# A change to a kernel

A Trainium2 kernel in raw Bass. Each change is traced through the code before it is run; then its result is given, and at the end why.

## The inputs

From the reference program:

~~~python
D_MODEL = 1024
BATCH = 1
SEQ = 256
DEPTH = 1
SSM_WIDTH = D_MODEL // 2
SSM_GROUP = 16
SSM_GROUPS = SSM_WIDTH // SSM_GROUP
SSM_STATE = 64
DT_MIN = 1e-3
DT_MAX = 1e-1
ATTN_HEADS = 8
HEAD_DIM = 64
ATTN_WIDTH = ATTN_HEADS * HEAD_DIM
MOBA_BLOCK = 256
MOBA_TOPK = 3
Q_CHUNK = 64
ROPE_THETA = 500000.0
ROT_DIM = HEAD_DIM // 4
IN_WIDTH = SSM_WIDTH + 3 * ATTN_WIDTH + 2 * D_MODEL
N_EXPERTS = 32
TOP_K = 4
D_FF = D_MODEL
SWIGLU_LIMIT = 7.0
SWIGLU_ALPHA = 1.702
EXPERT_ROWS = 256
RMS_EPS = 1e-5
kernel_name = 'hybrid_s5_moba_moe_block'
_drawn_inputs = setup_inputs
def setup_inputs(seed: int = 0) -> dict:
    key = jax.random.key(seed)
    ks = jax.random.split(key, 32)
    f32 = jnp.float32
    L, D, G, P, C = DEPTH, D_MODEL, SSM_GROUPS, SSM_STATE, SSM_GROUP
    def nrm(k, shape, scale):
        return jax.random.normal(k, shape, f32) * scale
    u01 = jax.random.uniform(ks[8], (L, G), f32)
    return {
        'x': nrm(ks[0], (BATCH, SEQ, D), 1.0),
        'c': nrm(ks[1], (BATCH, D), 1.0),
        'w_ada': nrm(ks[2], (L, D, 6 * D), D ** -0.5),
        'b_ada': nrm(ks[3], (L, 6 * D), 0.01),
        'g_mix': 1.0 + nrm(ks[4], (L, D), 0.01),
        'w_in': nrm(ks[5], (L, D, IN_WIDTH), D ** -0.5),
        'ssm_a_re': -0.5 + nrm(ks[6], (L, G, P), 0.01),
        'ssm_a_im': math.pi * jnp.arange(P, dtype=f32) + nrm(ks[7], (L, G, P), 0.01),
        'ssm_log_dt': math.log(DT_MIN) + u01 * (math.log(DT_MAX) - math.log(DT_MIN)),
        'ssm_b_re': nrm(ks[9], (L, G, P, C), (2 * C) ** -0.5),
        'ssm_b_im': nrm(ks[10], (L, G, P, C), (2 * C) ** -0.5),
        'ssm_c_re': nrm(ks[11], (L, G, C, P), (2 * P) ** -0.5),
        'ssm_c_im': nrm(ks[12], (L, G, C, P), (2 * P) ** -0.5),
        'ssm_d': nrm(ks[13], (L, SSM_WIDTH), 1.0),
        'w_glu': nrm(ks[14], (L, SSM_WIDTH, 2 * D), SSM_WIDTH ** -0.5),
        'w_attn_o': nrm(ks[15], (L, ATTN_WIDTH, D), ATTN_WIDTH ** -0.5),
        'w_out': nrm(ks[16], (L, D, D), D ** -0.5),
        'g_ffn': 1.0 + nrm(ks[17], (L, D), 0.01),
        'w_router': nrm(ks[18], (L, D, N_EXPERTS), D ** -0.5),
        'b_router': nrm(ks[19], (L, N_EXPERTS), 0.01),
        'w_gu': nrm(ks[20], (L, N_EXPERTS, D, 2 * D_FF), D ** -0.5),
        'b_gu': nrm(ks[21], (L, N_EXPERTS, 2 * D_FF), 0.01),
        'w_down': nrm(ks[22], (L, N_EXPERTS, D_FF, D), D_FF ** -0.5),
        'b_down': nrm(ks[23], (L, N_EXPERTS, D), 0.01),
        'g_final': 1.0 + nrm(ks[24], (D,), 0.01),
    }
def setup_inputs(seed=0):
    import zlib
    import numpy as np
    out = dict(_drawn_inputs(seed))
    spreads = {}
    factors = {'g_mix': 6.193,
     'ssm_a_re': 64.0,
     'ssm_log_dt': 20.947,
     'ssm_b_re': 22.472,
     'ssm_b_im': 32.195,
     'ssm_c_re': 25.152,
     'ssm_c_im': 22.018,
     'b_gu': 40.565,
     'b_down': 56.534,
     'g_final': 33.396,
     'ssm_a_im': 5.989,
     'g_ffn': 6.719,
     'b_router': 6.316}
    for name, (base, spread) in spreads.items():
        noise = np.random.default_rng([zlib.crc32(name.encode()), seed]).standard_normal(out[name].shape)
        drawn = base * np.exp(spread * noise) if base else spread * noise
        out[name] = jnp.asarray(drawn.astype(out[name].dtype))
    for name, factor in factors.items():
        out[name] = (out[name] * factor).astype(out[name].dtype)
    return out
~~~

## The kernel

This version passes the check below. Parts that the changes do not touch are left out, as marked.

~~~python
from contextlib import ExitStack
import numpy as np
import concourse.bass as bass
from concourse import mybir
F32 = mybir.dt.float32
I32 = mybir.dt.int32
ALU = mybir.AluOpType
ACT = mybir.ActivationFunctionType
AX = mybir.AxisListType
P = 128
D = 1024
T = 256
TT = T // P
KD = D // P
W = D // 2
KW = W // P
HEADS, HD = 8, 64
G, N, C = 32, 64, 16
ST = G * N // P
EXPERTS, TOPK = 32, 4
CAP = 64
OVER = 15
ITEMS = EXPERTS + OVER
# ... lines 24 to 32 left out
C_ID, C_COS, C_SIN, C_ROT, C_TRI, C_CAUSAL = 0, 128, 384, 640, 768, 896
# ... lines 34 to 36 left out
R_C, R_GMIX, R_GFFN, R_ADA, R_D, R_ALL = 0, 8, 16, 24, 72, 76
SH1, SC1, GT1, SH2, SC2, GT2 = (8 * j for j in range(6))
# ... lines 39 to 65 left out
def build(nc, x, c, w_ada, b_ada, g_mix, w_in, a_re, a_im, log_dt, b_re, b_im, c_re, c_im, ssm_d,
# ... lines 67 to 79 left out
    cols = sb("cols", [P, R_ALL])
    mod = sb("mod", [P, 6 * KD])
    scale1 = sb("scale1", [P, KD])
    scale2 = sb("scale2", [P, KD])
# ... lines 84 to 86 left out
    ident = cst[:, C_ID:C_ID + P]
    zone = sb("zone", [P, 19456])
# ... lines 89 to 95 left out
    uT = cut(KW * T).rearrange("p (m t) -> p m t", m=KW)
    qT = cut(KW * T).rearrange("p (m t) -> p m t", m=KW)
    kT = cut(KW * T).rearrange("p (m t) -> p m t", m=KW)
    oT = cut(KW * T).rearrange("p (m t) -> p m t", m=KW)
    v_tok = cut(TT * W).rearrange("p (i n) -> p i n", i=TT)
    gaT = xn_tok[:, :, :].rearrange("p i d -> p (i d)").rearrange("p (m t) -> p m t", m=KD)
    gbT = cut(KD * T).rearrange("p (m t) -> p m t", m=KD)
    z = cut(4 * 512).rearrange("p (b r n) -> p b r n", b=2, r=2)
    BT = cut(2 * KW * P).rearrange("p (r m n) -> p r m n", r=2, m=KW)
    CT = cut(2 * KW * P).rearrange("p (r m n) -> p r m n", r=2, m=KW)
    gates = z.rearrange("p b r n -> p (b r n)")
    gate_mix, gate_ffn = gates[:, 0:D], gates[:, D:2 * D]
# ... lines 108 to 114 stand in the diff
    mergedT = esin.rearrange("p s t -> p (s t)")[:, 0:2048].rearrange("p (m t) -> p m t", m=KD)
    ybT = esin.rearrange("p s t -> p (s t)")[:, 2048:4096].rearrange("p (m t) -> p m t", m=KD)
# ... lines 117 to 122 left out
    b_in = kT.rearrange("p m t -> p (m t)")[:, 0:512].rearrange("p (r s c) -> p r s c", r=2, s=ST)
    c_in = oT.rearrange("p m t -> p (m t)")[:, 0:512].rearrange("p (r m n) -> p r m n", r=2, m=KW)
    sprow = gbT.rearrange("p m t -> p (m t)")[0:ST, :].rearrange("p (j n) -> p j n", n=P)
# ... lines 126 to 130 left out
    acc = cut(TT * D).rearrange("p (i n) -> p i n", i=TT)
# ... lines 132 to 135 left out
    ysb = cut(D // 2)
    pickw = cut(2 * TT * P).rearrange("p (i h n) -> p i h n", i=TT, h=2)
# ... lines 138 to 160 left out
    ps = ctx.enter_context(nc.psum_tensor("ps", [P, 8, 512], F32))
    arrived = [sem(f"arrived{s}") for s in range(SLOTS)]
    w_used = sem("w_used")
# ... lines 164 to 174 left out
    S = {n: sem(n) for n in names}
    def linker(eng, s):
        count = [0]
        def link(ins):
            count[0] += 1
            ins.then_inc(s, 1)
            eng.wait_ge(s, count[0])
# ... lines 182 to 190 left out
    def double(eng, link, n, scratch):
        w = min(ST, 512 // n)
        for s in range(0, ST, w):
            shape = [P, w, n - 1]
            cn, sn = (e[:, s:s + w, n:n + 1].to_broadcast(shape) for e in (ecos, esin))
# ... lines 196 to 202 left out
            link(eng.tensor_tensor(esin[:, s:s + w, n + 1:2 * n], t0, t1, ALU.add))
    def kp(w):
# ... lines 205 to 218 stand in the diff
    def slot(n, k):
        return ring[:, n % SLOTS, :].rearrange("p (k n) -> p k n", k=k)
    with nc.Block() as block:
        @block.sync
        def _(sp):
            sp.dma_start(rows[R_C:R_C + KD, :], c.rearrange("a (k p) -> (a k) p", p=P)).then_inc(S["rows_in"], 16)
            sp.dma_start(rows[R_GMIX:R_GMIX + KD, :], g_mix.rearrange("a (k p) -> (a k) p", p=P)).then_inc(S["rows_in"], 16)
            sp.dma_start(rows[R_GFFN:R_GFFN + KD, :], g_ffn.rearrange("a (k p) -> (a k) p", p=P)).then_inc(S["rows_in"], 16)
            sp.dma_start(rows[R_ADA:R_ADA + 6 * KD, :], b_ada.rearrange("a (k p) -> (a k) p", p=P)).then_inc(S["rows_in"], 16)
            sp.dma_start(rows[R_D:R_D + KW, :], ssm_d.rearrange("a (k p) -> (a k) p", p=P)).then_inc(S["rows_in"], 16)
            sp.dma_start(ident, const[:, C_ID:C_ID + P]).then_inc(S["ident_in"], 16)
            for n, src in enumerate(pieces):
                if n >= SLOTS:
                    sp.wait_ge(w_used, n - SLOTS + 1)
# ... lines 233 to 238 stand in the diff
                gu = w_gu[0, bass.ds(e, 1)].rearrange("e (k p) n -> p (e k) n", p=P)
                dn = w_down[0, bass.ds(e, 1)].rearrange("e (k p) n -> p (e k) n", p=P)
                for j in range(SLOTS):
                    sp.wait_ge(w_used, item * SLOTS + (PRE + j - SLOTS + 1))
                    src = gu[:, j:j + 1, :] if j < GU_PIECES else dn[:, 2 * (j - GU_PIECES):2 * (j - GU_PIECES) + 2, :]
                    sp.dma_start(slot(PRE + j, src.shape[1]), src).then_inc(arrived[slot_of[j]], 16)
            with sp.Fori(0, EXPERTS) as i:
                expert_load(i, i)
            sp.wait_ge(S["item_sb"], 4)
            count = sp.value_load(icnt[0:1, 0:1], min_val=EXPERTS, max_val=ITEMS)
            with sp.If(count > EXPERTS):
                with sp.Fori(EXPERTS, ITEMS) as i:
                    with sp.If(i < count):
                        expert_load(i, sp.value_load(itab[0:1, bass.ds(i, 1)], min_val=0, max_val=EXPERTS - 1))
            for i in range(TT):
                sp.wait_ge(S["fin_out"], i + 1)
                sp.dma_start(out[0, P * i:P * i + P, :], x_tok[:, i, :]).then_inc(S["out_stored"], 16)
            sp.wait_ge(S["out_stored"], 16 * TT)
        @block.tensor
        def _(pe):
            mm = nc.tensor.matmul
            def take(n):
                pe.wait_ge(arrived[n % SLOTS], 16 * (n // SLOTS + 1))
            pe.wait_ge(S["rows_in"], 80)
# ... lines 263 to 297 stand in the diff
                if h == 0:
                    if g < 2:
                        pe.wait_ge(S["h_sb"], KD)
                    else:
                        pe.wait_ge(S["proj_sb"], g - 1)
                for kk in range(4):
                    k = 4 * h + kk
                    if g == 3:
                        for i in range(TT):
                            last = mm(ps[:, b + i, :], hT[:, k, P * i:P * i + P], w[:, kk, :], start=(k == 0), stop=(k == KD - 1))
                    else:
                        for m in range(4):
                            last = mm(ps[:, b + m // 2, (m % 2) * T:(m % 2) * T + T], w[:, kk, P * m:P * m + P], hT[:, k, :],
                                      start=(k == 0 and m % 2 == 0), stop=(k == KD - 1), skip_group_check=True)
                last.then_inc(w_used, 1)
            def b_u(j):
                if j == 0:
                    pe.wait_ge(S["proj_sb"], 3)
                    pe.wait_ge(S["rot_read"], 2)
                else:
                    pe.wait_ge(S["bu_read"], j)
                for q in range(2):
                    s = 2 * j + q
                    a = 32 * (s % 4)
                    for r in range(2):
                        last = mm(ps[:, 4 + q, T * r:T * r + T], BT[a:a + 32, r, s // 4, :], uT[a:a + 32, s // 4, :],
                                  start=True, stop=True, skip_group_check=True)
                last.then_inc(S["bu_up"], 1)
# ... lines 326 to 332 stand in the diff
                    s = 2 * j + q
                    m, a = s // 4, 32 * (s % 4)
                    for r in range(2):
                        last = mm(ps[a:a + 32, 6, (m % 2) * T:(m % 2) * T + T], CT[:, r, m, a:a + 32],
                                  xs[:, j % 2, r, T * q:T * q + T], start=(r == 0), stop=(r == 1), skip_group_check=True)
                last.then_inc(S["xs_read"], 1)
            def b_and_c():
                pe.wait_ge(S["Bblk_set"], 1)
                pe.wait_ge(S["sprm_sb"], 1)
                for r in range(2):
                    for m in range(KW):
# ... lines 344 to 346 left out
                for r in range(2):
                    pe.wait_ge(S[f"Cblk{r}_set"], 1)
                    if r == 1:
                        pe.wait_ge(S["BT_sb"], 1)
# ... lines 351 to 354 left out
            def rotate(src, n):
                pe.wait_ge(S["proj_sb"], 1 + n)
# ... lines 357 to 362 left out
                for m in range(KW):
                    last = mm(ps[:, 4 + m // 2, (m % 2) * T:(m % 2) * T + T], cst[:, C_ROT:C_ROT + P], src[:, m, :],
                              start=True, stop=True, skip_group_check=True)
                last.then_inc(S["rot_up"], 1)
# ... lines 367 to 373 stand in the diff
                mm(ps[:, 7, 0:P], qT[a:a + HD, m, 0:P], kT[a:a + HD, m, 0:P], start=True, stop=True, skip_group_check=True)
                mm(ps[:, 7, P:3 * P], qT[a:a + HD, m, P:T], kT[a:a + HD, m, :], start=True, stop=True,
                   skip_group_check=True).then_inc(S["sc_up"], 1)
            def weigh(h):
                a = HD * (h % 2)
                pe.wait_ge(S["probs"], h + 1)
                for j in range(3):
                    last = nc.tensor.transpose(ps[:, 7, P * j:P * j + P], prob[:, P * j:P * j + P], ident)
                last.then_inc(S["probsT_up"], 1)
                pe.wait_ge(S["probsT_sb"], h + 1)
                mm(ps[a:a + HD, 7, 0:T], v_tok[:, 0, HD * h:HD * h + HD], probT[:, 0:T], start=True, stop=False,
                   skip_group_check=True)
                mm(ps[a:a + HD, 7, P:T], v_tok[:, 1, HD * h:HD * h + HD], probT[:, T:3 * P], start=False, stop=True,
                   skip_group_check=True).then_inc(S["o_up"], 1)
            for n in range(16):
# ... lines 389 to 392 left out
                    b_and_c()
                if n == 2:
# ... lines 395 to 444 stand in the diff
            def router(i):
                pe.wait_ge(S["x1"], 1)
                pe.wait_ge(S["late_in"], 80)
                pe.wait_ge(S["h2_sb"], KD * (i + 1))
                for k in range(KD):
                    for h in range(2):
                        a = P * i + CAP * h
                        last = mm(ps[CAP * h:CAP * h + CAP, 4 + i, 0:EXPERTS], hT[:, k, a:a + CAP], wr[:, k, :],
                                  start=(k == 0), stop=(k == KD - 1), skip_group_check=True)
# ... lines 454 to 464 stand in the diff
                    for kk in range(2):
                        k = 2 * n + kk
                        for h in range(2):
                            last = mm(ps[:, 4 + 2 * i + h, :], mergedT[:, k, P * i:P * i + P], w[:, kk, 512 * h:512 * h + 512],
                                      start=(k == 0), stop=(k == KD - 1))
                    if i == TT - 1:
                        last.then_inc(w_used, 1)
# ... lines 472 to 486 left out
            mm(ps[0:EXPERTS, 6, 0:1], sel[:, 1, :], ones[:, 0:1], start=False, stop=True, skip_group_check=True).then_inc(S["pos_up"], 1)
# ... lines 488 to 493 left out
            mm(ps[0:EXPERTS, 6, 1:2], cst[0:EXPERTS, C_TRI32:C_TRI32 + EXPERTS], chunk[:, 3:4], start=True, stop=True,
               skip_group_check=True)
            mm(ps[0:1, 6, 2:3], ones[0:EXPERTS, 0:1], chunk[:, 3:4], start=True, stop=True,
               skip_group_check=True).then_inc(S["cum_up"], 1)
            pe.wait_ge(S["rT_sb"], 1)
            pe.wait_ge(S["hot_set"], 1)
            for i in range(TT):
                for a in (0, CAP):
                    t = P * i + a
                    mm(ps[a:a + CAP, 4, 48 * i:48 * i + ITEMS], rowT[:, 0, t:t + CAP], hot[:, 0, 0:ITEMS], start=True, stop=False,
                       skip_group_check=True)
                    mm(ps[a:a + CAP, 4, 48 * i:48 * i + ITEMS], ones[:, 0:CAP], hot[:, 1, 0:ITEMS], start=False, stop=True,
                       skip_group_check=True)
                    mm(ps[a:a + CAP, 5, 48 * i:48 * i + ITEMS], rowT[:, 1, t:t + CAP], hot[:, 0, 0:ITEMS], start=True, stop=True,
                       skip_group_check=True)
            mm(ps[0:1, 6, 8:8 + ITEMS], cst[:, C_E:C_E + 1], hot[:, 0, 0:ITEMS], start=True, stop=True,
               skip_group_check=True).then_inc(S["item_up"], 1)
            def gather():
                for f in range(KD):
                    for i in range(TT):
                        for c in range(3):
                            last = mm(ps[:, 2, CAP * f:CAP * f + CAP], xpart[:, c, i, P * f:P * f + P], pick[:, i, :],
                                      start=(i == 0 and c == 0), stop=(i == TT - 1 and c == 2), skip_group_check=True)
                last.then_inc(S["hg_up"], 1)
# ... lines 518 to 524 stand in the diff
                pe.wait_ge(S["pickw_set"], i + 1)
                for t in range(TT):
# ... lines 527 to 540 stand in the diff
                for b in range(2):
                    for h in range(2):
                        mm(ps[CAP * h:CAP * h + CAP, b, :], hotb, bgu_rows[:, D * b + 512 * h:D * b + 512 * h + 512],
                           start=True, stop=False, skip_group_check=True)
                pe.wait_ge(S["hg_sb"], i + 1)
                for j in range(GU_PIECES):
                    pe.wait_ge(arrived[slot_of[j]], i * 16 + 16 * (round_of[j] + 1))
                    w = slot(PRE + j, 1)
                    for b in range(2):
                        for h in range(2):
                            last = mm(ps[CAP * h:CAP * h + CAP, b, :], hg[:, j, :],
                                      w[:, 0, D * b + 512 * h:D * b + 512 * h + 512],
                                      start=False, stop=(j == GU_PIECES - 1), skip_group_check=True)
                    last.then_inc(w_used, 1)
# ... lines 555 to 565 left out
                for j in range(DN_PIECES):
# ... lines 567 to 573 left out
                    last.then_inc(w_used, 1)
# ... lines 575 to 582 left out
        def _(act):
# ... lines 584 to 588 left out
            nc.scalar.activation(cond[:, :], cols[:, R_C:R_C + KD], ACT.Sigmoid).then_inc(S["cond_half"], 1)
# ... lines 590 to 598 left out
            for i in range(TT):
                link(nc.scalar.activation(hT[:, 4 * i:4 * i + 4, :].rearrange("p k t -> p (k t)"), x_tok[:, i, :], ACT.Square,
# ... lines 601 to 612 stand in the diff
            for k in range(KD // 2, KD):
                nc.scalar.activation(hT[:, k, :], ps[:, k // 2, (k % 2) * T:(k % 2) * T + T], ACT.Identity,
                                     bias=mod[:, SH1 + k:SH1 + k + 1], scale=scale1[:, k:k + 1]).then_inc(S["h_sb"], 1)
            def head(h):
                act.wait_ge(S["negmax"], h + 1)
                for j, (a, b) in enumerate(((0, P), (P, 3 * P))):
# ... lines 619 to 622 left out
                nc.scalar.copy(probT[:, :], ps[:, 7, 0:3 * P]).then_inc(S["probsT_sb"], 1)
                act.wait_ge(S["o_up"], h + 1)
# ... lines 625 to 631 stand in the diff
                    act.wait_ge(S["BT_up"], 1)
                    nc.scalar.copy(BT[:, :, :, :].rearrange("p r m n -> p (r m n)"), ps[:, 6:8, :].rearrange("p b n -> p (b n)")).then_inc(S["BT_sb"], 1)
                    for r in range(2):
# ... lines 635 to 657 stand in the diff
            act.wait_ge(S["zeroed"], 1)
            act.dma_start(bgu_rows[0:EXPERTS, :], b_gu[0]).then_inc(S["late_in"], 16)
            act.dma_start(bdn_rows[0:EXPERTS, :], b_down[0]).then_inc(S["late_in"], 16)
            act.dma_start(gfin, g_final.rearrange("(a d) -> a d", a=1).to_broadcast([P, D])).then_inc(S["late_in"], 16)
            for i in range(TT):
# ... lines 663 to 665 left out
                nc.scalar.activation(stat[:, 1, i:i + 1], stat[:, 0, i:i + 1], ACT.Sqrt, bias=stat[:, 3, 0:1], scale=1.0 / D).then_inc(S["sq2"], 1)
                act.wait_ge(S["x2T_up"], i + 1)
                for k in range(i * KD // 2, KD):
                    nc.scalar.activation(hT[:, k, P * i:P * i + P], ps[:, 2 * i + k // 4, P * (k % 4):P * (k % 4) + P], ACT.Identity,
                                         bias=mod[:, SH2 + k:SH2 + k + 1], scale=scale2[:, k:k + 1]).then_inc(S["h2_sb"], 1)
                nc.scalar.copy(xpart[:, 0, i], xn_tok[:, i, :]).then_inc(S["xh_set"], 1)
            for i in range(TT):
# ... lines 673 to 675 left out
                nc.scalar.copy(xpart[:, 1, i], gate_rest[:, i, :]).then_inc(S["xm_set"], 1)
            act.wait_ge(S["rT_up"], 1)
            act.wait_ge(S["zeroed"], 1)
            nc.scalar.copy(rowT[0:EXPERTS, :, :].rearrange("p j t -> p (j t)"), ps[0:EXPERTS, 3, :]).then_inc(S["rT_sb"], 1)
# ... lines 680 to 686 stand in the diff
                nc.scalar.activation(sig, gate, ACT.Sigmoid, scale=ALPHA).then_inc(S["sig_set"], 1)
                combine_copies(i)
                act.wait_ge(S["actT_up"], i + 1)
                nc.scalar.copy(actT.rearrange("p j h s -> p (j h s)"), ps[:, 4, :]).then_inc(S["actT_sb"], 1)
                act.wait_ge(w_used, i * SLOTS + (PRE + SLOTS))
                nc.scalar.copy(ysb, ps[:, 3, :]).then_inc(S["y_sb"], 1)
            with act.Fori(0, EXPERTS) as i:
                item(i)
            with act.If(count > EXPERTS):
                with act.Fori(EXPERTS, ITEMS) as i:
                    with act.If(i < count):
                        item(i)
            combine_copies(count)
            for i in range(TT):
# ... lines 701 to 704 left out
                nc.scalar.activation(stat[:, 1, i:i + 1], stat[:, 0, i:i + 1], ACT.Sqrt, bias=stat[:, 3, 0:1], scale=1.0 / D).then_inc(S["sq3"], 1)
        @block.gpsimd
        def _(pool):
# ... lines 708 to 718 left out
            for j in range(8):
# ... lines 720 to 734 left out
                nc.gpsimd.tensor_tensor(xi, xi, t, ALU.add).then_inc(S["xs_set"], 1)
                pool.wait_ge(S["xs_set"], j + 1)
            pool.wait_ge(S["merged"], 2)
            for dst in (bgu_rows, bdn_rows):
                link(nc.gpsimd.memset(dst, 0.0))
            nc.gpsimd.memset(rowT, 0.0).then_inc(S["zeroed"], 1)
            for i in range(TT):
                pool.wait_ge(S["xh_set"], i + 1)
                nc.gpsimd.tensor_tensor(gate_rest[:, i, :], xn_tok[:, i, :], xpart[:, 0, i], ALU.subtract).then_inc(S["xr_set"], 1)
# ... lines 744 to 753 stand in the diff
            V = nc.vector
# ... lines 755 to 758 left out
            V.tensor_copy(cols[:, :], ps[:, 7, 0:R_ALL]).then_inc(S["cols_sb"], 1)
            dve.wait_ge(S["cols_sb"], 1)
            dve.wait_ge(S["cond_half"], 1)
            link(V.tensor_tensor(cond[:, :], cond[:, :], cols[:, R_C:R_C + KD], ALU.mult))
            V.tensor_copy(condb[:, :, :], cond[:, :].unsqueeze(2).to_broadcast([P, KD, 32])).then_inc(S["cond_set"], 1)
# ... lines 764 to 766 left out
            def mod_group(ap, n):
                return ap[:, 2 * KD * n:2 * KD * (n + 1)].rearrange("p (j c) -> p c j", j=4)
            def modT(bank):
                return ps[:, bank, :].rearrange("p (c j r) -> p c j r", c=4, j=4)[:, :, :, 0]
# ... lines 771 to 811 left out
            dve.wait_ge(S["modT_up"], 1)
            V.tensor_tensor(mod_group(mod, 0), modT(5), mod_group(cols[:, R_ADA:R_ADA + 6 * KD], 0), ALU.add).then_inc(S["mod1_sb"], 1)
            dve.wait_ge(S["mod1_sb"], 1)
            V.scalar_tensor_tensor(scale1[:, :], mod[:, SC1:SC1 + KD], 1.0, cols[:, R_GMIX:R_GMIX + KD], ALU.add, ALU.mult).then_inc(S["scale1_set"], 1)
            dve.wait_ge(S["scale1_set"], 1)
            dve.wait_ge(S["xT_up"], 1)
            for k in range(KD // 2):
                V.tensor_scalar(hT[:, k, :], ps[:, k // 2, (k % 2) * T:(k % 2) * T + T], scale1[:, k:k + 1],
                                mod[:, SH1 + k:SH1 + k + 1], ALU.mult, ALU.add).then_inc(S["h_sb"], 1)
            dve.wait_ge(S["bc_in"], 64)
# ... lines 822 to 841 left out
            def rotary(n):
                dst = (qT, kT)[n]
# ... lines 844 to 858 left out
            def recurrence(j):
# ... lines 860 to 870 left out
                V.tensor_tensor(tz[1], br, sn, ALU.mult).then_inc(S["bu_read"], 1)
                dve.wait_ge(S["turn"], 3 * j + 3)
                dve.wait_ge(S["bu_read"], j + 1)
                V.tensor_tensor(zz[0], zz[0], tz[0], ALU.add).then_inc(S["turned"], 1)
# ... lines 875 to 882 left out
            def head(h):
                b = h % 2
                dve.wait_ge(S["sc_up"], h + 1)
                link(V.tensor_tensor(prob[:, :], ps[:, 7, 0:3 * P], cst[:, C_CAUSAL:C_CAUSAL + 3 * P], ALU.add))
# ... lines 887 to 896 left out
            def skip(m):
# ... lines 898 to 903 stand in the diff
            rotary(0)
            square(V, link, T // 2)
            double(V, link, T // 2, tmp)
            V.engine_nop().then_inc(S["phases"], 1)
# ... lines 908 to 914 stand in the diff
                if h + 2 < 8:
# ... lines 916 to 943 stand in the diff
                if i == 0:
                    dve.wait_ge(S["out_up"], 1)
                else:
                    dve.wait_ge(w_used, PRE)
                scr = xn_tok[:, i, :]
                link(V.tensor_tensor(scr, ps[:, 4 + 2 * i:6 + 2 * i, :].rearrange("p b n -> p (b n)"), gate_mix[:, :], ALU.mult))
                V.tensor_tensor(x_tok[:, i, :], x_tok[:, i, :], scr, ALU.add).then_inc(S["x1"], 1)
# ... lines 951 to 956 left out
            for k in range(KD // 2):
                V.tensor_scalar(hT[:, k, P:T], ps[:, 2, P * k:P * k + P], scale2[:, k:k + 1],
                                mod[:, SH2 + k:SH2 + k + 1], ALU.mult, ALU.add).then_inc(S["h2_sb"], 1)
            sel, pos, wgt, ex, eq, run = (rt[:, j] for j in range(6))
            dve.wait_ge(S["ones_set"], 1)
            for i in range(TT):
# ... lines 963 to 973 left out
                V.tensor_tensor(sel[:, i, :], sel[:, i, :], eq[:, i, :], ALU.add).then_inc(S["sel_set"], 1)
# ... lines 975 to 981 left out
            V.scalar_tensor_tensor(pos, ps[:, 7, 0:TT * EXPERTS].rearrange("p (i e) -> p i e", i=TT), 1.0, sel,
                                   ALU.add, ALU.mult).then_inc(S["pos_sb"], 1)
# ... lines 984 to 986 left out
            V.tensor_scalar(chunk[:, 3:4], chunk[:, 0:1], float(3 * CAP), chunk[:, 2:3], ALU.is_gt, ALU.add).then_inc(S["extra_set"], 1)
# ... lines 988 to 1010 left out
            V.tensor_scalar(icnt[:, 0:1], ps[0:1, 6, 2:3], float(EXPERTS), None, ALU.add).then_inc(S["item_sb"], 1)
            dve.wait_ge(S["item_sb"], 4)
            def expert_of(i):
                V.tensor_copy(hotb, hot[:, 0, bass.ds(i, 1)].to_broadcast([P, CAP])).then_inc(S["hotb_set"], 1)
            def modulated(done):
                dve.wait_ge(S["hg_up"], done)
                V.tensor_tensor(hg, ps[:, 2, :].rearrange("p (f s) -> p f s", f=KD),
                                scale2[:, :].unsqueeze(2).to_broadcast([P, KD, CAP]), ALU.mult).then_inc(S["hg_half"], 1)
                dve.wait_ge(S["hg_half"], done)
# ... lines 1020 to 1029 stand in the diff
                                               wI[:, t, bass.ds(col, 1)], ALU.is_equal, ALU.mult)
                        last.then_inc(S["pickw_set" if t + h == 2 else "pickw_half"], 1)
            def add_item(i):
# ... lines 1033 to 1038 stand in the diff
                dve.wait_ge(S["hg_up"], i + 1)
                choose(i + 2)
                weights_of(i, i)
                dve.wait_ge(w_used, i * SLOTS + (PRE + GU_PIECES))
# ... lines 1043 to 1048 left out
                V.scalar_tensor_tensor(act_, up, 1.0, gate, ALU.add, ALU.mult).then_inc(S["act_set"], 1)
# ... lines 1050 to 1055 left out
            with dve.If(count > EXPERTS):
                with dve.Fori(EXPERTS, ITEMS) as i:
# ... lines 1058 to 1064 stand in the diff
                dve.wait_ge(S["ffn_gated"], t + 1)
                V.tensor_tensor(x_tok[:, t, :], x_tok[:, t, :], acc[:, t, :], ALU.add).then_inc(S["x_but_last"], 1)
            dve.wait_ge(S["x_but_last"], TT)
            for t in range(TT):
                for h in range(2):
                    n = 2 * t + h
# ... lines 1071 to 1077 stand in the diff
                link(V.reciprocal(stat[:, 2, i:i + 1], stat[:, 1, i:i + 1]))
                V.scalar_tensor_tensor(x_tok[:, i, :], x_tok[:, i, :], stat[:, 2, i:i + 1], gfin, ALU.mult, ALU.mult).then_inc(S["fin_out"], 1)
# ... lines 1080 to 1094 left out
~~~

## The check

Each version is built for the chip and then run in the instruction-level simulator with its race detector on. The run must end, and the outputs must be finite and agree with the reference within bounds. A version can fail by a data race, a semaphore race, a deadlock, NaN or inf, wrong values, a read of memory that it has not written, or a refusal by the build. The simulator fills memory that was never written with NaN and refuses most reads of bytes that still belong to an earlier tile.

## Change 1, to the kernel above

~~~diff
--- before.py
+++ after.py
@@ -108,7 +108,7 @@
     xs = sb("xs", [P, 2, 2, 512])
     tmp = sb("tmp", [P, 2, 512])
     ptmp = sb("ptmp", [P, 512])
-    modrow = (ptmp[:, :], tmp[:, 0, :], tmp[:, 1, :])
+    modrow = [gbT.rearrange("p m t -> p (m t)")[:, 512 * j:512 * j + 512] for j in (1, 2, 3)]
     gluT = ecos.rearrange("p s t -> p (s t)")[:, 0:KW * T].rearrange("p (m t) -> p m t", m=KW)
     yaT = ecos.rearrange("p s t -> p (s t)")[:, 1024:3072].rearrange("p (m t) -> p m t", m=KD)
     sigb = ecos.rearrange("p s t -> p (s t)")[:, 3072:4096].rearrange("p (m t) -> p m t", m=KW)
@@ -205,14 +205,29 @@
         return w.rearrange("(k p) n -> p k n", p=P)
     GROUPS = (1, 2, 0, 3, 4, 5, 6, 7)
     ada, win, glu, wao, wo = kp(w_ada[0]), kp(w_in[0]), kp(w_glu[0]), kp(w_attn_o[0]), kp(w_out[0])
-    pieces = [ada[:, k:k + 1, 0:2 * D] for k in range(KD)]
-    pieces += [win[:, 4 * h:4 * h + 4, W * g:W * g + W] for g in GROUPS for h in range(2)]
-    pieces += [ada[:, k:k + 1, 2 * D * j:2 * D * (j + 1)] for j in (1, 2) for k in range(KD)]
-    pieces += [glu[:, :, W * j:W * j + W] for j in (0, 2, 1, 3)]
-    pieces += [wao[:, :, W * j:W * j + W] for j in range(2)]
-    pieces += [wo[:, 2 * j:2 * j + 2, :] for j in range(4)]
-    PRE = len(pieces)
-    PIECE_ADA1, PIECE_IN, PIECE_ADA2, PIECE_GLU, PIECE_AO, PIECE_OUT = 0, 8, 24, 40, 44, 46
+    BEHIND = {2: 3, 3: 3, 4: 3, 5: 4, 6: 3}
+    order = [("ada", k) for k in range(KD)]
+    for n in range(16):
+        order.append(("in", n))
+        order += [("ada", len([o for o in order if o[0] == "ada"]) + a) for a in range(BEHIND.get(n, 0))]
+    order += [("ao", j) for j in range(2)] + [("glu", j) for j in range(4)] + [("out", j) for j in range(4)]
+    place = {o: n for n, o in enumerate(order)}
+    PRE = len(order)
+    def source(kind, n):
+        if kind == "ada":
+            return ada[:, n % KD:n % KD + 1, 2 * D * (n // KD):2 * D * (n // KD + 1)]
+        if kind == "in":
+            return win[:, 4 * (n % 2):4 * (n % 2) + 4, W * GROUPS[n // 2]:W * GROUPS[n // 2] + W]
+        if kind == "ao":
+            return wao[:, :, W * n:W * n + W]
+        if kind == "glu":
+            j = (0, 2, 1, 3)[n]
+            return glu[:, :, W * j:W * j + W]
+        return wo[:, 2 * n:2 * n + 2, :]
+    pieces = [source(*o) for o in order]
+    first_behind = [KD + sum(BEHIND.get(m, 0) for m in range(n)) for n in range(16)]
+    ada_behind = [range(first_behind[n], first_behind[n] + BEHIND.get(n, 0)) for n in range(16)]
+    MOD_BANK = (5, 6, 7)
     GU_PIECES, DN_PIECES = 8, 4
     slot_of = [(PRE + j) % SLOTS for j in range(SLOTS)]
     round_of = [(PRE + j) // SLOTS for j in range(SLOTS)]
@@ -233,6 +248,9 @@
                 sp.dma_start(slot(n, src.shape[1]), src).then_inc(arrived[n % SLOTS], 16)
                 if n == KD:
                     sp.dma_start(cst[:, P:], const[:, P:]).then_inc(S["const_in"], 16)
+                    for r, (b, cc) in enumerate(((b_re, c_re), (b_im, c_im))):
+                        sp.dma_start(b_in[:, r], b[0].rearrange("(s q) p c -> (q p) s c", q=2)).then_inc(S["bc_in"], 16)
+                        sp.dma_start(c_in[:, r], cc[0].rearrange("(m g) c p -> (g c) m p", m=KW)).then_inc(S["bc_in"], 16)
                 if n == 3:
                     sp.dma_start(x_tok[:, :, :], x[0].rearrange("(i p) d -> p i d", p=P)).then_inc(S["x_in"], 16)
             def expert_load(item, e):
@@ -263,35 +281,41 @@
             pe.wait_ge(S["ident_in"], 16)
             nc.tensor.transpose(ps[:, 7, 0:R_ALL], rows[:, :], cst[0:R_ALL, C_ID:C_ID + R_ALL]).then_inc(S["cols_up"], 1)
             pe.wait_ge(S["cond_set"], 1)
-            def modulation_products(first, bank, ks):
-                for k in ks:
-                    take(first + k)
-                    w = slot(first + k, 1)
+            def modulation_products(pieces):
+                for a in pieces:
+                    k, bank = a % KD, MOD_BANK[a // KD]
+                    if a == KD:
+                        pe.wait_ge(S["CT1_sb"], 1)
+                    if a == 2 * KD:
+                        pe.wait_ge(S["BT_sb"], 1)
+                    take(place["ada", a])
+                    w = slot(place["ada", a], 1)
                     for j in range(4):
                         last = mm(ps[32 * j:32 * j + 32, bank, :], condb[:, k, :], w[:, 0, 512 * j:512 * j + 512],
                                   start=(k == 0), stop=(k == KD - 1), skip_group_check=True)
                     last.then_inc(w_used, 1)
-            def modulation_columns(bank, n):
+            def modulation_columns(n):
+                bank = MOD_BANK[n]
                 pe.wait_ge(S["modrow_sb"], n + 1)
                 for cb in range(4):
                     last = nc.tensor.transpose(ps[:, bank, P * cb:P * cb + P], modrow[n][:, P * cb:P * cb + P], ident)
                 last.then_inc(S["modT_up"], 1)
-            modulation_products(PIECE_ADA1, 5, range(4))
+            modulation_products(range(4))
             pe.wait_ge(S["ssm_rows"], 1)
             for j in range(5):
                 last = nc.tensor.transpose(ps[:, 6, ST * j:ST * j + ST], sprow[:, j, :], cst[0:ST, C_ID:C_ID + ST])
             last.then_inc(S["sprm_up"], 1)
-            modulation_products(PIECE_ADA1, 5, range(4, 6))
+            modulation_products(range(4, 6))
             pe.wait_ge(S["xn1"], TT)
             for k in range(KD):
                 for i in range(TT):
                     last = nc.tensor.transpose(ps[:, k // 2, (k % 2) * T + P * i:(k % 2) * T + P * i + P],
                                                xn_tok[:, i, P * k:P * k + P], ident)
             last.then_inc(S["xT_up"], 1)
-            modulation_products(PIECE_ADA1, 5, range(6, 8))
-            modulation_columns(5, 0)
+            modulation_products(range(6, 8))
+            modulation_columns(0)
             def proj(g, h):
-                n = PIECE_IN + 2 * g + h
+                n = place["in", 2 * g + h]
                 take(n)
                 w = slot(n, 4)
                 b = 2 * (g % 2)
@@ -326,7 +350,7 @@
             def c_x(j):
                 pe.wait_ge(S["xs_set"], j + 1)
                 if j == 0:
-                    pe.wait_ge(S["CT1_sb"], 1)
+                    pe.wait_ge(S["mod2_sb"], 1)
                 if j % 2 == 0 and j >= 2:
                     pe.wait_ge(S["y_skip"], j // 2)
                 for q in range(2):
@@ -367,7 +391,7 @@
             def scores(h):
                 if h == 0:
                     pe.wait_ge(S["rope_set"], 2)
-                    pe.wait_ge(S["BT_sb"], 1)
+                    pe.wait_ge(S["mod2_sb"], 2)
                 else:
                     pe.wait_ge(S["o_sb"], h)
                 a, m = HD * (h % 2), h // 2
@@ -395,50 +419,52 @@
                     rotate(qT, 0)
                 if n == 4:
                     rotate(kT, 1)
+                modulation_products(ada_behind[n])
+                if n == 6:
+                    modulation_columns(1)
+                if n == 7:
+                    modulation_columns(2)
                 if 6 <= n < 14:
                     b_u(n - 6)
                 if n >= 8:
                     c_x(n - 8)
                 if n >= 8:
                     weigh(n - 8)
-            pe.wait_ge(S["proj_sb"], 7)
-            modulation_products(PIECE_ADA2, 0, range(KD))
-            modulation_columns(0, 1)
-            modulation_products(PIECE_ADA2 + KD, 1, range(KD))
-            modulation_columns(1, 2)
-            for n, b in enumerate((0, 2, 4, 6)):
-                take(PIECE_GLU + n)
-                w = slot(PIECE_GLU + n, 4)
+            pe.wait_ge(S["o_sb"], HEADS)
+            pe.wait_ge(S["proj_sb"], 8)
+            for n in range(2):
+                take(place["ao", n])
+                w = slot(place["ao", n], 4)
+                for kk in range(KW):
+                    for m in range(4):
+                        last = mm(ps[:, 2 * n + m // 2, (m % 2) * T:(m % 2) * T + T], w[:, kk, P * m:P * m + P], oT[:, kk, :],
+                                  start=(kk == 0 and m % 2 == 0), stop=(kk == KW - 1), skip_group_check=True)
+                last.then_inc(w_used, 1)
                 if n == 0:
-                    pe.wait_ge(S["mod2_sb"], 1)
-                    pe.wait_ge(S["proj_sb"], 8)
-                    pe.wait_ge(S["gelu"], 1)
-                    pe.wait_ge(S["o_sb"], HEADS)
-                if n == 2:
-                    for j, t in enumerate((GT1, GT2)):
-                        for k in range(KD):
-                            bank = 4 + 2 * j + k // 4
-                            last = mm(ps[:, bank, P * (k % 4):P * (k % 4) + P], mod[:, t + k:t + k + 1].to_broadcast([P, P]), ident,
-                                      start=True, stop=True, skip_group_check=True)
-                        last.then_inc(S["row_up"], 1)
-                    pe.wait_ge(S["row_sb"], 2)
+                    pe.wait_ge(S["bu_read"], KW * 2)
+                else:
+                    pe.wait_ge(S["y_skip"], KW)
+                for k in range(KD):
+                    t = (GT1, GT2)[n] + k
+                    last = mm(ps[:, 4 + 2 * n + k // 4, P * (k % 4):P * (k % 4) + P], mod[:, t:t + 1].to_broadcast([P, P]), ident,
+                              start=True, stop=True, skip_group_check=True)
+                last.then_inc(S["row_up"], 1)
+            pe.wait_ge(S["gelu"], 1)
+            for n, b in enumerate((4, 6, 0, 2)):
+                take(place["glu", n])
+                w = slot(place["glu", n], 4)
+                if n < 2:
+                    pe.wait_ge(S["row_sb"], n + 1)
+                else:
+                    pe.wait_ge(S["yb_used"], n - 1)
                 for kk in range(KW):
                     for m in range(4):
                         last = mm(ps[:, b + m // 2, (m % 2) * T:(m % 2) * T + T], w[:, kk, P * m:P * m + P], gluT[:, kk, :],
                                   start=(kk == 0 and m % 2 == 0), stop=(kk == KW - 1), skip_group_check=True)
                 last.then_inc(w_used, 1)
-            for n in range(2):
-                take(PIECE_AO + n)
-                w = slot(PIECE_AO + n, 4)
-                pe.wait_ge(S["ya_set"], 1)
-                for kk in range(KW):
-                    for m in range(4):
-                        last = mm(ps[:, 2 * n + m // 2, (m % 2) * T:(m % 2) * T + T], w[:, kk, P * m:P * m + P], oT[:, kk, :],
-                                  start=(kk == 0 and m % 2 == 0), stop=(kk == KW - 1), skip_group_check=True)
-                last.then_inc(w_used, 1)
             def router_columns(i):
                 pe.wait_ge(S["xn2"], i + 1)
-                pe.wait_ge(S["yb_used"], 2)
+                pe.wait_ge(S["ya_set"], 2)
                 for k in range(KD):
                     last = nc.tensor.transpose(ps[:, 2 * i + k // 4, P * (k % 4):P * (k % 4) + P], xn_tok[:, i, P * k:P * k + P], ident)
                 last.then_inc(S["x2T_up"], 1)
@@ -454,11 +480,11 @@
                 last.then_inc(S["logit_up"], 1)
             for i in range(TT):
                 for n in range(4):
-                    w = slot(PIECE_OUT + n, 2)
+                    w = slot(place["out", n], 2)
                     if i == 0:
-                        take(PIECE_OUT + n)
+                        take(place["out", n])
                         if n == 0:
-                            pe.wait_ge(S["ya_set"], 2)
+                            pe.wait_ge(S["ya_set"], 1)
                         pe.wait_ge(S["merged"], 1 if n < 2 else 2)
                     if i == 1 and n == 2:
                         router_columns(0)
@@ -518,7 +544,6 @@
             pe.wait_ge(S["pick_set"], 1)
             pe.wait_ge(S["x_split"], TT)
             gather()
-            pe.wait_ge(S["ysb_zero"], 1)
             pe.wait_ge(S["item_sb"], 4)
             count = pe.value_load(icnt[0:1, 0:1], min_val=EXPERTS, max_val=ITEMS)
             def combine(i):
@@ -527,14 +552,14 @@
                     for h in range(2):
                         last = nc.tensor.transpose(ps[:, 5, T * h + P * t:T * h + P * t + P], pickw[:, t, h, :], ident)
                 last.then_inc(S["pwT_up"], 1)
-                pe.wait_ge(S["y_sb"], i)
+                pe.wait_ge(S["y_sb"], i + 1)
                 pe.wait_ge(S["pwT_sb"], i + 1)
                 for t in range(TT):
                     for h in range(2):
                         if t + h:
-                            pe.wait_ge(S["comb_add"], i * 4 + (2 * t + h - 1))
+                            pe.wait_ge(S["comb_add"], i * 4 + (2 * t + h))
                         else:
-                            pe.wait_ge(S["comb_add"], i * 4)
+                            pe.wait_ge(S["comb_add"], i * 4 + 1)
                         mm(ps[:, 6 + h, :], pickwT[:, h, P * t:P * t + P], ysb, start=True, stop=True).then_inc(S["comb_up"], 1)
             def item(i):
                 pe.wait_ge(S["hotb_set"], i + 1)
@@ -601,12 +626,9 @@
                                           accum_out=stat[:, 0, i:i + 1]))
             nc.scalar.activation(stat[:, 1, :], stat[:, 0, :], ACT.Sqrt, bias=stat[:, 3, 0:1], scale=1.0 / D).then_inc(S["sq1"], 1)
             def row_copy(n):
-                act.wait_ge(w_used, (KD, PIECE_ADA2 + KD, PIECE_ADA2 + 2 * KD)[n])
-                nc.scalar.copy(modrow[n], ps[:, (5, 0, 1)[n], :]).then_inc(S["modrow_sb"], 1)
+                act.wait_ge(w_used, place["ada", KD * (n + 1) - 1] + 1)
+                nc.scalar.copy(modrow[n], ps[:, MOD_BANK[n], :]).then_inc(S["modrow_sb"], 1)
             row_copy(0)
-            for r, (b, cc) in enumerate(((b_re, c_re), (b_im, c_im))):
-                act.dma_start(b_in[:, r], b[0].rearrange("(s q) p c -> (q p) s c", q=2)).then_inc(S["bc_in"], 16)
-                act.dma_start(c_in[:, r], cc[0].rearrange("(m g) c p -> (g c) m p", m=KW)).then_inc(S["bc_in"], 16)
             act.wait_ge(S["mod1_sb"], 1)
             act.wait_ge(S["scale1_set"], 1)
             act.wait_ge(S["xT_up"], 1)
@@ -625,7 +647,7 @@
                 a = HD * (h % 2)
                 nc.scalar.copy(oT[a:a + HD, h // 2, :], ps[a:a + HD, 7, 0:T]).then_inc(S["o_sb"], 1)
             for g, dst in enumerate((qT, kT, uT, v_tok, gaT[:, 0:4, :], gaT[:, 4:8, :], gbT[:, 0:4, :], gbT[:, 4:8, :])):
-                act.wait_ge(w_used, PIECE_IN + 2 * g + 2)
+                act.wait_ge(w_used, place["in", 2 * g + 1] + 1)
                 nc.scalar.copy(dst, ps[:, 2 * (g % 2):2 * (g % 2) + 2, :].rearrange(
                     "p b (m t) -> p (b m) t", t=dst.shape[2])).then_inc(S["proj_sb"], 1)
                 if g == 0:
@@ -635,23 +657,24 @@
                         act.wait_ge(S[f"CT{r}_up"], 1)
                         nc.scalar.activation(CT[:, r].rearrange("p m n -> p (m n)"), ps[:, 4 + 2 * r, :], ACT.Copy,
                                              scale=(1.0 if r == 0 else -1.0)).then_inc(S[f"CT{r}_sb"], 1)
+                if g in (1, 2):
+                    row_copy(g)
                 if g >= 3 and g < 7:
                     head(2 * g - 6), head(2 * g - 5)
             act.wait_ge(S["y_skip"], KW)
             nc.scalar.activation(gluT, uT, ACT.Gelu_apprx_tanh).then_inc(S["gelu"], 1)
-            row_copy(1)
-            row_copy(2)
+            act.wait_ge(S["proj_sb"], 8)
+            nc.scalar.activation(gbT, gbT, ACT.Sigmoid).then_inc(S["sig_gb"], 1)
+            for j, dst in enumerate((gate_mix, gate_ffn)):
+                act.wait_ge(S["row_up"], j + 1)
+                nc.scalar.copy(dst[:, :], ps[:, 4 + 2 * j:6 + 2 * j, :].rearrange("p b n -> p (b n)")).then_inc(S["row_sb"], 1)
             nc.scalar.activation(gaT, gaT, ACT.Sigmoid).then_inc(S["sig_ga"], 1)
-            nc.scalar.activation(gbT, gbT, ACT.Sigmoid).then_inc(S["sig_gb"], 1)
             for h in range(2):
-                if h == 1:
-                    for j, dst in enumerate((gate_mix, gate_ffn)):
-                        act.wait_ge(S["row_up"], j + 1)
-                        nc.scalar.copy(dst[:, :], ps[:, 4 + 2 * j:6 + 2 * j, :].rearrange("p b n -> p (b n)")).then_inc(S["row_sb"], 1)
-                act.wait_ge(w_used, PIECE_GLU + 2 * h + 2)
+                act.wait_ge(w_used, place["glu", 2 * h + 1] + 1)
                 if h == 1:
                     act.wait_ge(S["ya_set"], 1)
-                nc.scalar.activation(sigb, ps[:, 4 * h + 2:4 * h + 4, :].rearrange("p b (m t) -> p (b m) t", t=T), ACT.Sigmoid).then_inc(S["sigb_set"], 1)
+                b = 6 - 4 * h
+                nc.scalar.activation(sigb, ps[:, b:b + 2, :].rearrange("p b (m t) -> p (b m) t", t=T), ACT.Sigmoid).then_inc(S["sigb_set"], 1)
             act.wait_ge(S["merged"], 2)
             act.dma_start(wr[:, :, :], w_router[0].rearrange("(k p) e -> p k e", p=P)).then_inc(S["late_in"], 16)
             act.dma_start(brt[:, :], b_router.to_broadcast([P, EXPERTS])).then_inc(S["late_in"], 16)
@@ -680,7 +703,7 @@
             act.wait_ge(S["item_sb"], 4)
             count = act.value_load(icnt[0:1, 0:1], min_val=EXPERTS, max_val=ITEMS)
             def combine_copies(i):
-                act.wait_ge(S["pwT_up"], i + 1)
+                act.wait_ge(S["pwT_up"], i + 2)
                 nc.scalar.copy(pickwT.rearrange("p h t -> p (h t)"), ps[:, 5, :]).then_inc(S["pwT_sb"], 1)
             def item(i):
                 act.wait_ge(S["gated"], i + 1)
@@ -744,10 +767,10 @@
                 pool.wait_ge(S["xm_set"], i + 1)
                 nc.gpsimd.tensor_tensor(xpart[:, 2, i], gate_rest[:, i, :], xpart[:, 1, i], ALU.subtract).then_inc(S["x_split"], 1)
                 pool.wait_ge(S["x_split"], i + 1)
-            link(nc.gpsimd.memset(acc, 0.0))
+            nc.gpsimd.memset(acc, 0.0).then_inc(S["comb_add"], 1)
             pool.wait_ge(w_used, PRE)
-            link(nc.gpsimd.memset(pickw, 0.0))
-            nc.gpsimd.memset(ysb, 0.0).then_inc(S["ysb_zero"], 1)
+            nc.gpsimd.memset(pickw, 0.0).then_inc(S["pwT_up"], 1)
+            nc.gpsimd.memset(ysb, 0.0).then_inc(S["y_sb"], 1)
         @block.vector
         def _(dve):
             link = linker(dve, S["lnD"])
@@ -898,6 +921,13 @@
                 dve.wait_ge(S["xs_read"], 2 * m + 2)
                 V.scalar_tensor_tensor(uT[:, m, :], uT[:, m, :], cols[:, R_D + m:R_D + m + 1],
                                        ps[:, 6, (m % 2) * T:(m % 2) * T + T], ALU.mult, ALU.add).then_inc(S["y_skip"], 1)
+            def modulation(n):
+                dve.wait_ge(S["modT_up"], n + 1)
+                V.tensor_tensor(mod_group(mod, n), modT(MOD_BANK[n]), mod_group(cols[:, R_ADA:R_ADA + 6 * KD], n),
+                                ALU.add).then_inc(S["mod2_sb"], 1)
+                dve.wait_ge(S["mod2_sb"], n)
+                if n == 2:
+                    link(V.scalar_tensor_tensor(scale2[:, :], mod[:, SC2:SC2 + KD], 1.0, cols[:, R_GFFN:R_GFFN + KD], ALU.add, ALU.mult))
             dve.wait_ge(S["phase_lo"], 1)
             square(V, link, T // 4)
             double(V, link, T // 4, tmp)
@@ -908,7 +938,9 @@
             rotary(1)
             dve.wait_ge(S["BT_up"], 1)
             dve.wait_ge(S["CT1_up"], 1)
+            modulation(1)
             recurrence(0)
+            modulation(2)
             recurrence(1)
             for h in range(HEADS):
                 head(h)
@@ -916,28 +948,21 @@
                     recurrence(h + 2)
                 if h % 2 == 1:
                     skip(h // 2)
-            for n in (1, 2):
-                dve.wait_ge(S["modT_up"], n + 1)
-                last = V.tensor_tensor(mod_group(mod, n), modT(n - 1), mod_group(cols[:, R_ADA:R_ADA + 6 * KD], n), ALU.add)
-                if n == 1:
-                    link(last)
-            last.then_inc(S["mod2_sb"], 1)
-            dve.wait_ge(S["mod2_sb"], 1)
-            link(V.scalar_tensor_tensor(scale2[:, :], mod[:, SC2:SC2 + KD], 1.0, cols[:, R_GFFN:R_GFFN + KD], ALU.add, ALU.mult))
-            for h in range(2):
-                dve.wait_ge(S["sigb_set"], h + 1)
-                V.tensor_tensor(yaT[:, 4 * h:4 * h + 4, :], ps[:, 4 * h:4 * h + 2, :].rearrange("p b (m t) -> p (b m) t", t=T), sigb,
-                                ALU.mult).then_inc(S["ya_set"], 1)
-            dve.wait_ge(S["sig_ga"], 1)
             dve.wait_ge(S["sig_gb"], 1)
             for h in range(2):
+                dve.wait_ge(w_used, place["ao", h] + 1)
+                V.tensor_tensor(ybT[:, 4 * h:4 * h + 4, :], ps[:, 2 * h:2 * h + 2, :].rearrange("p b (m t) -> p (b m) t", t=T),
+                                gbT[:, 4 * h:4 * h + 4, :], ALU.mult).then_inc(S["yb_used"], 1)
+            dve.wait_ge(S["sig_ga"], 1)
+            dve.wait_ge(S["yb_used"], 2)
+            for h in range(2):
                 m4 = slice(4 * h, 4 * h + 4)
+                b = 4 - 4 * h
+                dve.wait_ge(S["sigb_set"], h + 1)
+                V.tensor_tensor(yaT[:, m4, :], ps[:, b:b + 2, :].rearrange("p b (m t) -> p (b m) t", t=T), sigb,
+                                ALU.mult).then_inc(S["ya_set"], 1)
                 dve.wait_ge(S["ya_set"], h + 1)
                 link(V.tensor_tensor(mergedT[:, m4, :], yaT[:, m4, :], gaT[:, m4, :], ALU.mult))
-                dve.wait_ge(w_used, PIECE_AO + h + 1)
-                V.tensor_tensor(ybT[:, m4, :], ps[:, 2 * h:2 * h + 2, :].rearrange("p b (m t) -> p (b m) t", t=T),
-                                gbT[:, m4, :], ALU.mult).then_inc(S["yb_used"], 1)
-                dve.wait_ge(S["yb_used"], h + 1)
                 V.tensor_tensor(mergedT[:, m4, :], mergedT[:, m4, :], ybT[:, m4, :], ALU.add).then_inc(S["merged"], 1)
             dve.wait_ge(S["row_sb"], 2)
             for i in range(TT):
@@ -1020,10 +1045,9 @@
                 V.tensor_tensor(hg, hg, mod[:, SH2:SH2 + KD].unsqueeze(2).to_broadcast([P, KD, CAP]), ALU.add).then_inc(S["hg_sb"], 1)
             expert_of(0)
             modulated(1)
-            dve.wait_ge(S["ysb_zero"], 1)
             count = dve.value_load(icnt[0:1, 0:1], min_val=EXPERTS, max_val=ITEMS)
             def weights_of(col, i):
-                dve.wait_ge(S["pwT_up"], i)
+                dve.wait_ge(S["pwT_up"], i + 1)
                 for t in range(TT):
                     for h in range(2):
                         last = V.tensor_scalar(pickw[:, t, h, CAP * h:CAP * h + CAP], slots, posI[:, t, bass.ds(col, 1)],
@@ -1033,6 +1057,8 @@
                 for t in range(TT):
                     for h in range(2):
                         dve.wait_ge(S["comb_up"], i * 4 + (2 * t + h + 1))
+                        if t + h == 0:
+                            dve.wait_ge(S["comb_add"], i * 4 + 1)
                         V.tensor_tensor(acc[:, t, 512 * h:512 * h + 512], acc[:, t, 512 * h:512 * h + 512], ps[:, 6 + h, :],
                                         ALU.add).then_inc(S["comb_add"], 1)
             def item(i):
@@ -1058,7 +1084,7 @@
                     with dve.If(i < count):
                         item(i)
             weights_of(count, count)
-            dve.wait_ge(S["comb_add"], count * 4)
+            dve.wait_ge(S["comb_add"], count * 4 + 1)
             for t in range(TT):
                 V.tensor_tensor(acc[:, t, :], acc[:, t, :], gate_ffn[:, :], ALU.mult).then_inc(S["ffn_gated"], 1)
             for t in range(TT):
@@ -1071,7 +1097,7 @@
                     c = slice(512 * h, 512 * h + 512)
                     dve.wait_ge(S["comb_up"], count * 4 + (n + 1))
                     V.tensor_tensor(acc[:, t, c], ps[:, 6 + h, :], gate_ffn[:, c], ALU.mult).then_inc(S["comb_add"], 1)
-                    dve.wait_ge(S["comb_add"], count * 4 + (n + 1))
+                    dve.wait_ge(S["comb_add"], count * 4 + (n + 2))
                     V.tensor_tensor(x_tok[:, t, c], x_tok[:, t, c], acc[:, t, c], ALU.add).then_inc(S["fin"], 1)
             for i in range(TT):
                 dve.wait_ge(S["sq3"], i + 1)
~~~

### Trace

1. Hunks in order.
- `modrow` moves from `ptmp`/`tmp` to columns 512:2048 of `gbT`.
- The piece order is rebuilt: ada 8..23 fall behind in 2..6, and ao precedes glu. `MOD_BANK = (5, 6, 7)`.
- SP now issues the four `bc_in` DMAs into `b_in` (kT) and `c_in` (oT).
- PE: modulation products and columns by `place`; `c_x(0)` waits `mod2_sb` 1 and `scores(0)` waits `mod2_sb` 2.
- PE tail: ao into banks 0..3, gate rows into 4..7, glu into 4, 6, 0, 2; `router_columns` waits `ya_set` 2.
- `ysb_zero` goes; `comb_add`, `pwT_up` and `y_sb` each gain one Pool increment.
- ACT: row copies at g=1,2, gate copies earlier, `sigb` banks 6 and 2.
- DVE: `modulation(1)` and `(2)` around `recurrence(0)`, ybT before yaT, counts shifted by one.

2. Piece order. `BEHIND` sums to 3+3+3+4+3 = 16, so ada reaches 23. PRE = 8+16+16+2+4+4 = 50, and the old list was 8+16+16+4+2+4 = 50. The inner comprehension is evaluated before `+=`, so at n=2 it yields 8,9,10, at n=3 11..13, at n=4 14..16, at n=5 17..20, at n=6 21..23. `first_behind[2]` = 8, `[5]` = 17, `[6]` = 21 match. PE calls `modulation_products(ada_behind[n])` after the projection of n, then consumes ao, glu, out in list order. Each piece gives one `w_used`, so `place[...]+1` is the right count. GU 8 + DN 4 gives 12 per item, so SLOTS is 12, and `take` uses the same index as SP. Shapes are all 2048 elements per partition.

3. Does `modrow` in `gbT` overwrite live bytes? `sprow[:, 4, :]` is columns 512:640, under `modrow[0]`. PE transposes it before products 4..7, and `row_copy(0)` waits `w_used` 8. The Trainium skill's TensorE page says matmuls complete in program order, so that read is finished. The next `gbT` writer is the ACT copy for g=6, after `w_used` for piece in 13; PE issues that after `modulation_columns(2)` at n=7. The overlap with PE's read of `sprow` is closed in both directions, on printed lines.

4. `bc_in` from SP. n=8 is below SLOTS, so these DMAs go out with no wait; formerly ACT had waited `w_used` 8. Do kT[0:512] or oT[0:512] hold something earlier? Printed kT writes are the ACT copy for g=1 and rotary, oT writes the head copies, all later than `dve.wait_ge(S["bc_in"], 64)`. Four DMAs of 16 still make 64, so only the full count is used. Lines 117-122, 126-130 and 771-811 are left out; no printed line shows another early user.

5. Modulation 1, bank 6. Its earlier users are `sprm`, B and C. At a=8 PE waits `CT1_sb`, incremented after ACT reads bank 6; BT was read before it. B waited `sprm_sb`. Each `start=True` covers its own 32-partition quadrant, so the four groups do not clear one another. Interleaved projections use banks 0..3 and rotations 4,5. ACT `row_copy(1)` waits for ada 15, PE then waits `modrow_sb` 2 and transposes; DVE reads after `modT_up` 2. `c_x(0)` into bank 6 waits `mod2_sb` 1.

6. Modulation 2, bank 7. At a=16 PE waits `BT_sb`. `row_copy(2)` waits for ada 23, issued at n=6. `scores(0)` waits `mod2_sb` 2. Its call is among left-out lines; since `scores(h)` waits `o_sb` h and `weigh(h-1)` runs at n=h+7, a uniform call must sit at n=h+8, after columns(2) at n=7.

7. Is there a cycle? PE n=6: proj(3,0) needs `proj_sb` 2, columns(1) needs `modrow_sb` 2. ACT at g=1 waits only for ada 15, issued at n=4. `b_u(0)` needs `proj_sb` 3, from g=2's copy, which precedes `row_copy(2)`. DVE does `modulation(1)` and `recurrence(0)`; PE n=7 does columns(2), then `b_u(1)` on `bu_read` 1. DVE takes `modT_up` 3, gives `mod2_sb` 2, and PE n=8 continues. No edge returns to a later PE step.

8. Tail banks. ao writes 0..3 after `proj_sb` 8 and `o_sb` 8. Gate row 1 writes 4,5 after `bu_read` 8; row 2 writes 6,7 after `y_skip` 4, and bank 7's last reader gave `o_sb` 8. GT1 (16..23) is in group 1 and GT2 (40..47) in group 2, both set before `scores(0)`. glu n=0 into 4,5 waits `row_sb` 1; n=1 into 6,7 waits `row_sb` 2; n=2 into 0,1 waits `yb_used` 1; n=3 into 2,3 waits `yb_used` 2, each given by the reader of those banks. Sources 0,2,1,3 put values in 4 and 0 and gates in 6 and 2, as `b = 4 - 4 * h` and `b = 6 - 4 * h` read.

9. After glu: out i=0 uses 4,5 after `ya_set` 1; i=1 uses 6,7, whose sigmoid read precedes `ya_set` 1 through `sigb_set` 1. `router_columns` uses 0..3 after `ya_set` 2, covering DVE on 0,1 and ACT on 2,3.

10. Does the earlier ACT write of `gates` meet recurrence readers of z? ACT has waited `y_skip` 4, which follows `xs_read` 8 and Pool's `xs_set` 8. The old copy reached Pool's last work through the same events. ybT in esin comes after DVE's own `xs_read` 8 wait. `sigb` rewriting waits `ya_set` 1. ACT reaches gelu and the gate copies with PE's `row_up` 1,2 issued before its gelu wait, so no deadlock.

11. Shared counters: can another increment stand in for Pool's?
- `pwT_up`: DVE `weights_of(0,0)` waits 1, which only Pool can give, since PE's transposes follow `pickw_set` 1. ACT i=0 waits 2 and item i waits i+2, matching 1+(i+1).
- `comb_add`: before DVE's first add it waits `i*4+1` = 1, which only Pool gives. PE i=0 waits 1,1,2,3: bank 6 again after add 0, bank 7 again after add 1. Item 10 waits 41,41,42,43. At the end DVE waits count*4+2..+5 after its own multiplications.
- `y_sb`: PE `combine(0)` waits 1. ACT's first increment follows `combine_copies(0)`, `actT_up` 1 and `w_used` PRE+12. The call to `combine` sits in left-out lines, but `combine_copies` comes before the `actT_up` wait, consistent with combine before the down products; the wait then sees Pool's alone.

12. Removed `ysb_zero` also ordered DVE and PE behind Pool. DVE's first `pickw` write has `pwT_up` 1, its first `acc` access has `comb_add` 1, and PE's `ysb` read has `y_sb` 1. Pool's `pickw` and `ysb` memsets touch different bytes, and both still follow `w_used` PRE.

13. Weighing. No printed line gives a fault. The riskiest new access is ACT writing `modrow[0]` over `sprow` columns, closed by `act.wait_ge(w_used, ...)` at 8. The residual risk is an unseen early user of kT/oT against the SP loads. A pass is the forecast.

Verdict before the run: it passes the check (chance of passing: 83 in 100).

### Result

The version passed the check.

## Why change 1 passed

A near version failed with a data race:

~~~text
RaceCondition: Single-core race (core 0)
READ(zone) without proper synchronization with prior op WRITE(zone) which is Activation instruction #61, but this READ is only synchronized with Activation instructions through #59.
Prior Instruction I-1820 : ACT TensorCopy wait:S[w_used]>=40 out=[dt.float32@zone_set+14336:[[19456, 128], [1, 1024]]] in=[dt.float32@ps_set+1024:[[4096, 128], [1, 1024]]]  update:S[proj_sb]++1
Current Instruction I-1823 : ACT Activation out=[dt.float32@zone_set+13312:[[19456, 128], [1, 2048]]] in=[dt.float32@zone_set+13312:[[19456, 128], [1, 2048]], 0, 1, 0] func=ActivationFunctionType.Sigmoid  update:S[sig_gb]++1
~~~

From that version to this one:

~~~diff
--- before.py
+++ after.py
@@ -664,4 +664,5 @@
             act.wait_ge(S["y_skip"], KW)
             nc.scalar.activation(gluT, uT, ACT.Gelu_apprx_tanh).then_inc(S["gelu"], 1)
+            act.wait_ge(S["proj_sb"], 8)
             nc.scalar.activation(gbT, gbT, ACT.Sigmoid).then_inc(S["sig_gb"], 1)
             for j, dst in enumerate((gate_mix, gate_ffn)):
~~~

The easiest break was ScalarE reading its own recent write. For g=7, ACT copies into `gbT[:, 4:8, :]`, then `nc.scalar.activation(gbT, gbT, ACT.Sigmoid)` reads all of `gbT`. The change puts this sigmoid right after the gelu. What keeps it right is `act.wait_ge(S["proj_sb"], 8)`: the eighth copy makes that count, so its write has completed.

The near version lacks exactly this line. Its message names I-1820, the copy of 1024 elements at 14336 waiting `w_used` 40 (8+16+16 pieces) and giving `proj_sb`, and I-1823, the sigmoid over 2048 elements at 13312. The reader was synchronized only through #59; the writer is #61. PE's own `proj_sb` 8 wait did not help, because no ACT wait before that sigmoid depended on it.

The rule comes from the message: program order on ACT does not order this read after write. The Trainium skill's VectorE page also reports a stale ScalarE result read by the next operation, for an accumulator output used as `scale`.

The first kernel has the same sigmoid with no printed wait on the eighth copy. `row_copy(1)`, `row_copy(2)` and the `gaT` sigmoid stood between; that these satisfied the detector is likely, not shown.

The trace in hindsight. The forecast was right, but no step tested the pair that the near version broke on. Step 8 uses `proj_sb` 8 only for PE's banks, and step 10 orders the gate copies without asking what orders the `gbT` sigmoid after the g=7 copy. Step 13 calls `modrow[0]` the riskiest access; the near run points to the sigmoid. 

The pass settles, for the simulator, the early kT/oT loads of step 4, the shared counters of step 11 and the absence of a cycle in step 7. Steps 4, 6 and 11 leaned on left-out lines: early users of kT/oT, the call to `scores`, and the call to `combine`. Behaviour on a chip is not run.

To carry over. When a ScalarE operation is moved closer to an earlier ScalarE write that it reads, look for an ACT wait from which that write's completion follows, or an explicit drain, before the read; a wait held by PE does not serve unless a later ACT wait depends on it.
